# A change to a kernel

A Trainium2 kernel in raw Bass. Each change is traced through the code before it is run; then its result is given, and at the end why.

## The inputs

From the reference program:

~~~python
D_MODEL = 1024
BATCH = 1
SEQ = 512
DEPTH = 2
DEC_BATCH = 8
DEC_SEQ = 8
PAST_LEN = 2048
PAGE_SIZE = 128
HEAD_DIM = 64
MIX_WIDTH = D_MODEL
NSA_HEADS = 8
NSA_KV_HEADS = 2
NSA_GROUP = NSA_HEADS // NSA_KV_HEADS
NSA_WIDTH = NSA_HEADS * HEAD_DIM
KV_W = NSA_KV_HEADS * HEAD_DIM
CONV_CH = MIX_WIDTH - NSA_WIDTH
N_BRANCH = 3
CMP_BLOCK = 32
CMP_STRIDE = 16
CMP_HIDDEN = 128
SEL_BLOCK = 64
N_SELECT = 16
WINDOW = 512
CONV_WIDTH = 31
D_FF = 2816
FFN_CONV_WIDTH = 3
ROPE_THETA = 10000.0
EPS = 1e-6
Q_BLOCK = 128
GATE_COLS = NSA_HEADS * N_BRANCH
IN_COLS = NSA_WIDTH + 6 * KV_W + GATE_COLS + 2 * CONV_CH
kernel_name = "hymba_nsa_conformer_convffn_step"
~~~

The reference program's inputs, by name, type and shape:

~~~text
x_prompt: float32 [1, 512, 1024]
x_sample: float32 [8, 8, 1024]
cache_k_cmp: float32 [2, 160, 128, 2, 64]
cache_v_cmp: float32 [2, 160, 128, 2, 64]
cache_k_slc: float32 [2, 160, 128, 2, 64]
cache_v_slc: float32 [2, 160, 128, 2, 64]
state_k_win: float32 [2, 8, 512, 2, 64]
state_v_win: float32 [2, 8, 512, 2, 64]
state_conv: float32 [2, 8, 30, 512]
state_ffn_conv: float32 [2, 8, 2, 2816]
page_table: int32 [8, 16]
attn_norm: float32 [2, 1024]
w_in: float32 [2, 1024, 2328]
q_norm: float32 [2, 64]
k_norm: float32 [2, 3, 64]
kc_norm: float32 [2, 64]
cmp_pos: float32 [2, 32, 64]
cmp_w1_k: float32 [2, 2048, 128]
cmp_w2_k: float32 [2, 128, 64]
cmp_w1_v: float32 [2, 2048, 128]
cmp_w2_v: float32 [2, 128, 64]
conv_w: float32 [2, 31, 512]
conv_b: float32 [2, 512]
conv_ln_g: float32 [2, 512]
conv_ln_b: float32 [2, 512]
w_out: float32 [2, 1024, 1024]
ffn_norm: float32 [2, 1024]
w_up: float32 [2, 1024, 5632]
ffn_conv_w: float32 [2, 3, 2816]
ffn_conv_b: float32 [2, 2816]
w_down: float32 [2, 2816, 1024]
~~~

## The kernel

This version passes the check below. Parts that the changes do not touch are left out, as marked.

~~~python
from collections import defaultdict
from contextlib import ExitStack
import concourse.bass as bass
import numpy as np
from concourse import mybir
F32 = mybir.dt.float32
BF16 = mybir.dt.bfloat16
I32 = mybir.dt.int32
U32 = mybir.dt.uint32
ALU = mybir.AluOpType
ACT = mybir.ActivationFunctionType
X = mybir.AxisListType.X
ds = bass.ds
P = 128
DM, SEQ, DEPTH, DB, DS, PAST, PAGE = 1024, 512, 2, 8, 8, 2048, 128
HD, NH, NKV, G = 64, 8, 2, 4
CC = 512
DFF = 2816
WIN, CW, FW = 512, 31, 3
NSEL, SELB = 16, 64
CH = 128
EPS = 1e-6
SCALE = HD ** -0.5
NEG = -1e30
NS = DB * DS
NT = SEQ + NS
HN = NT // 2
KD = DM // P
CT = CC // P
FT = DFF // P
QKVC = NH * HD + 6 * NKV * HD + 3 * NH
NCH = 4
CHW = QKVC // NCH
TT = [(0, P), (1, P), (2, P), (3, P), (4, NS)]
NPOOL = DB * (PAST // PAGE) * 5 // 4
CHUNK = 16
NPAIR = CHUNK // 2
NCS = (PAST - 32) // CHUNK + 1
NCP = (SEQ - 32) // CHUNK + 1
NBLK = PAST // SELB
NCAND = NBLK - 2
NPICK = NSEL - 3
XSEG = CW - 1 + DS
XS0 = CW - 1 + SEQ
XW = XS0 + DB * XSEG
FSEG = FW - 1 + DS
FS0 = FW - 1 + SEQ
FWD = FS0 + DB * FSEG
FO_W = FWD - (FW - 1)
KVB = NH * HD
GB0 = KVB + 6 * P
def host_tables():
# ... lines 53 to 80 left out
    lower = np.tile((np.arange(NCAND)[None, :] < np.arange(NCAND)[:, None]).astype(f).reshape(1, -1), (64, 1))
# ... lines 82 to 87 left out
TAIL = XW - XS0
def host_layouts(a):
# ... lines 90 to 101 left out
    def cols(name, n):
        return a[name].reshape(DEPTH, n, P).transpose(0, 2, 1)
# ... lines 104 to 115 left out
    def blocks(name):
        return a[name].reshape(DEPTH, NPOOL, 8, 8, 2, NKV, HD).transpose(0, 1, 4, 6, 2, 3, 5)
    kvc = np.stack([blocks("cache_k_cmp"), blocks("cache_v_cmp")], 5).reshape(DEPTH, NPOOL, P, 256)
    ksT = a["cache_k_slc"].reshape(DEPTH, NPOOL, 8, 16, NKV, HD).transpose(0, 1, 4, 5, 3, 2).reshape(DEPTH, NPOOL, P, P)
    kwT = a["state_k_win"].reshape(DEPTH, DB, P, 4, NKV, HD).transpose(0, 1, 4, 5, 3, 2).reshape(DEPTH, DB, P, WIN)
    return {"x": xT, "w_qkv": qkv.reshape(DEPTH, NCH, P, KD * CHW), "w_glu": glu.reshape(DEPTH, 2 * CT, P, KD * P),
            "w_out": w_out.reshape(DEPTH, KD, P, KD * P), "w_up": w_up.reshape(DEPTH, 2 * FT, P, KD * P),
            "w_down": w_down.reshape(DEPTH, KD, P, FT * P), "w1": w1.reshape(DEPTH, P, 4096), "par": par,
            "hist": hist.reshape(DEPTH, P, CT * TAIL), "kvc": kvc, "ksT": ksT, "kwT": kwT,
            "cache_v_slc": a["cache_v_slc"], "state_k_win": a["state_k_win"], "state_v_win": a["state_v_win"],
            "page_table": a["page_table"]}
def build(nc, I, O):
    ctx = ExitStack()
    with ctx:
        def sb(name, shape, dt=F32):
            return ctx.enter_context(nc.sbuf_tensor(name, shape, dt))
        xT = sb("xT", [P, KD, NT])
        catT = sb("catT", [P, KD, NT])
        XC = sb("XC", [P, CT, XW])
        WR = sb("WR", [P, 4, KD, P])
        rA = sb("rA", [P, KD * NT])
        rB = sb("rB", [P, 2 * FT * P])
        rC = sb("rC", [P, FT * NT])
# ... lines 139 to 143 left out
        seen = sb("seen", [P, 4])
        winm = sb("winm", [64, WIN])
        newm = sb("newm", [64, DS])
        ov = sb("ov", [P, NCAND])
# ... lines 148 to 152 left out
        MS = sb("MS", [P, 5 * 14])
        RS = sb("RS", [P, 5 * 14])
        KM = sb("KM", [P, 4])
        nhalf = sb("nhalf", [P, 14])
        KN = sb("KN", [P, P])
        QB = sb("QB", [P, DB, 64])
        GR = sb("GR", [64, DB * 3])
        st = sb("st", [P, 2 * 16])
        MX = sb("MX", [64, P + 64])
# ... lines 162 to 167 left out
        ps = ctx.enter_context(nc.psum_tensor("ps", [P, 8, 512], F32))
        PV, FP = par[:, PV0:FP0], par[:, FP0:GN0]
        Gn, kcg, w2 = par[:, GN0:KG0], par[:, KG0:W20], par[:, W20:PARW]
        hT = rA[:, :].rearrange("p (k n) -> p k n", k=KD)
        WD = rB[:, :].rearrange("p (s n) -> p s n", s=2)
        Z = rC[:, 0:5 * QKVC].rearrange("p (t c) -> p t c", t=5)
        o = 5 * QKVC
        QT = rC[:, o:o + G * NT].rearrange("p (g n) -> p g n", g=G)
        o += G * NT
        KT = rC[:, o:o + 2 * NT].rearrange("p (b n) -> p b n", b=2)
# ... lines 178 to 181 left out
        CX = [rC[:, o + 254 * i:o + 254 * (i + 1)] for i in range(2)]
        CG = [rC[:, o + 508 + 254 * i:o + 508 + 254 * (i + 1)] for i in range(2)]
        o += 1728
        KcT = [rC[:, o + P * i:o + P * (i + 1)] for i in range(3)]
        Vc = [rC[:, o + P * (3 + i):o + P * (4 + i)] for i in range(3)]
        thl = [rC[:, 4096 + 576 * i:4672 + 576 * i] for i in range(2)]
        DG = rD[:, 0:CW * P]
        kvc = [rD[:, 0:4096], rC[:, 0:4096]]
        actT = rC[:, :].rearrange("p (f n) -> p f n", f=FT)
        lowf = catT[0:64, 0:2, :].rearrange("p k n -> p (k n)")[:, 0:NCAND * NCAND]
        SQ = [rA[:, 896 * i:896 * (i + 1)] for i in range(2)]
        R1, R2 = rA[:, 1792:2688], rA[:, 2688:3584]
        PTX = [rA[:, 3584 + 512 * i:4096 + 512 * i] for i in range(2)]
        PB = [rA[:, 1056 * i:1056 * (i + 1)] for i in range(2)]
        PT = [rA[:, 2112 + 1152 * i:2112 + 1152 * (i + 1)].rearrange("p (k n) -> p k n", k=9) for i in range(2)]
        S = rA[0:64, 0:2704]
        KwT, vwin = rA[:, 2704:3216], rA[:, 3216:3728]
        VN = rA[0:DS, 3728:3984]
        ksT, vsl = rB[:, 0:2048], rB[:, 2048:4096]
        PTS = rB[:, 4096:4096 + 23 * 64].rearrange("p (k n) -> p k n", k=23)
        w1 = [rD[:, 4096 + 2048 * i:6144 + 2048 * i].rearrange("p (j m) -> p j m", j=16) for i in range(2)]
        sq2 = [rD[:, 576 * i:576 * (i + 1)] for i in range(2)]
        nrs = rD[:, 1152:1728]
        gth = [rD[:, 2304 + 576 * i:2880 + 576 * i] for i in range(2)]
        GBf = [rD[:, 594 * i:594 * (i + 1)] for i in range(2)]
        gcf = [rD[:, 1188 + 594 * i:1782 + 594 * i] for i in range(2)]
        thf = [rD[:, 2376 + 594 * i:2970 + 594 * i] for i in range(2)]
        upf = [rD[:, 3564 + 576 * i:4140 + 576 * i] for i in range(2)]
        FS = rD[:, 4716:4716 + FT * 18].rearrange("p (f n) -> p f n", f=FT)
        gates_dram = nc.dram_tensor("gates_scratch", (NS, 24), F32, kind="Internal").ap()
        names = ("x_in0 x_in1 x_in2 x_in3 const_in pages_in const_ok idx_made setup par_in hist_in w1_in uc_out "
                 "wr_in0 wr_in1 wr_in2 wr_in3 wd_in0 wd_in1 unit_made z_made z_kept down_made sq_made sq_summed mu_made "
                 "var_made std_made h_made glu_gate glu_done conv_made diag_made pe_conv_made pe_conv_kept mu_taken "
                 "ln_made ln_tanh conv_done head_sq head_ms head_rs qk_done kv_out gates_out gates_in tr_made tr_kept "
                 "posb_made posb_kept kv_in xt_tr xt_cp hid_made cmp_in cmp_half cmp_th cmp_g cmp_out kn_sq kn_ms kn_rs kn_made "
                 "kct_made kct_kept vct_kept sc_made masked exped p_ready pt_made pt_kept o_made o_kept ks_in vs_in "
                 "win_in pv_done qb_made small_made slc_made win_made cmp_max cmp_exp pc_ready pct_made pct_kept "
                 "imp_made w_masked s_masked s_exped s_ready st_made st_kept s_kept x_upd ff_kept gb_ready gc_done "
                 "fs_saved ff_tanh act_done gb_zero ff_out y_out bulk_out dve_step").split()
        sh = {n: ctx.enter_context(nc.semaphore(n)) for n in names}
        def counter():
            seen_of = defaultdict(int)
            def count(name, k=1):
                seen_of[name] += k
                return sh[name], seen_of[name]
            return seen_of, count
        def halves(ap):
            return ap.rearrange("p (a n) -> p a n", a=2)
        def flat(ap):
            return ap.rearrange("p a n -> p (a n)")
        block = ctx.enter_context(nc.Block())
        @block.sync
        def _(sp):
            seen_of, count = counter()
            def ring(s, src):
                seen_of["unit_made"] += 1
                if seen_of["unit_made"] > 4:
                    sp.wait_ge(sh["unit_made"], seen_of["unit_made"] - 4)
                sp.dma_start(flat(WR[:, s]), src).then_inc(sh[f"wr_in{s}"], 16)
            def qkv(l, ch):
                sp.dma_start(WD[:, ch % 2, 0:KD * CHW], I["w_qkv"][l, ch]).then_inc(sh[f"wd_in{ch % 2}"], 16)
            def pages(b):
                return [sp.value_load(pgs[0:1, b * 16 + g:b * 16 + g + 1], min_val=0, max_val=NPOOL - 1) for g in range(16)]
            def fetch_cmp(l, b):
                for g, page in enumerate(pages(b)):
                    sp.dma_start(kvc[b % 2][:, 256 * g:256 * (g + 1)],
                                 I["kvc"][l, ds(page, 1)].rearrange("a p e -> (a p) e")).then_inc(sh["kv_in"], 16)
            def fetch_keys(l, b):
                for g, page in enumerate(pages(b)):
                    sp.dma_start(ksT[:, P * g:P * (g + 1)],
                                 I["ksT"][l, ds(page, 1)].rearrange("a p e -> (a p) e")).then_inc(sh["ks_in"], 16)
            def down(l, m):
                sp.dma_start(WD[:, m % 2], I["w_down"][l, m]).then_inc(sh[f"wd_in{m % 2}"], 16)
            for i in range(4):
                sp.dma_start(xT[:, 2 * i:2 * i + 2, :], I["x"][:, 2 * i:2 * i + 2, :]).then_inc(sh[f"x_in{i}"], 16)
            sp.dma_start(pgs[:, :], I["page_table"].rearrange("b m -> (b m)").rearrange("(a n) -> a n", a=1)).then_inc(sh["pages_in"], 16)
            for l in range(DEPTH):
                for s in range(4):
                    ring(s, I["w_glu"][l, s])
                if l:
                    sp.wait_ge(*count("down_made", KD))
# ... lines 263 to 267 left out
                for s in range(4):
                    ring(s, I["w_glu"][l, 4 + s])
                for ch in range(2, NCH):
                    sp.wait_ge(*count("z_made", 5))
                    qkv(l, ch)
                sp.wait_ge(*count("z_made", 10))
                sp.wait_ge(*count("glu_done", CT))
                sp.dma_start(O["uc"][l], XC[:, :, SEQ:XW]).then_inc(sh["uc_out"], 16)
                for s in range(4):
                    ring(s, I["w_out"][l, s])
                sp.wait_ge(sh["pages_in"], 16)
                sp.wait_ge(*count("pe_conv_made"))
                fetch_cmp(l, 0)
                fetch_keys(l, 0)
                sp.wait_ge(*count("conv_made", CT - 1))
                sp.wait_ge(*count("uc_out", 16))
                if l + 1 < DEPTH:
                    sp.dma_start(XC[:, :, XS0:XW], I["hist"][l + 1].rearrange("p (c n) -> p c n", c=CT)).then_inc(sh["hist_in"], 16)
                sp.wait_ge(*count("o_kept", 32))
                sp.wait_ge(*count("kv_out", 16 * 12))
                sp.wait_ge(*count("gates_out", 16))
                sp.wait_ge(*count("hid_made", 4))
                fetch_cmp(l, 1)
                for b in range(DB):
                    seen_of["pv_done"] += 1
                    if seen_of["pv_done"] > 1:
                        sp.wait_ge(sh["pv_done"], seen_of["pv_done"] - 1)
                    sp.dma_start(KwT, I["kwT"][l, b]).then_inc(sh["win_in"], 16)
                    sp.dma_start(vwin, I["state_v_win"][l, b].rearrange("(p j) h d -> p (j h d)", j=4)).then_inc(sh["win_in"], 16)
                    sp.dma_start(VN[:, 0:P], O["s_v_slc"][l, b].rearrange("s h d -> s (h d)")).then_inc(sh["win_in"], 16)
                    sp.dma_start(VN[:, P:2 * P], O["s_v_win"][l, b, WIN - DS:WIN].rearrange("s h d -> s (h d)")).then_inc(sh["win_in"], 16)
                    sp.wait_ge(*count("slc_made"))
                    if b + 1 < DB:
                        fetch_keys(l, b + 1)
                        sp.wait_ge(*count("hid_made", 2))
                    if b + 2 < DB:
                        fetch_cmp(l, b + 2)
                sp.wait_ge(sh["pv_done"], seen_of["pv_done"])
                for m in range(2):
                    down(l, m)
                for s in range(4):
                    ring(s, I["w_out"][l, 4 + s])
                for n in range(2 * FT):
                    ring(n % 4, I["w_up"][l, n])
                if l + 1 < DEPTH:
                    sp.wait_ge(*count("act_done", FT))
                    sp.dma_start(par[:, :], I["par"][l + 1]).then_inc(sh["par_in"], 16)
                for m in range(2, KD):
                    sp.wait_ge(sh["down_made"], l * KD + m - 1)
                    down(l, m)
# ... lines 318 to 322 left out
        def _(pool):
            seen_of, count = counter()
            pool.memset(ones[:, :], 1.0).then_inc(sh["const_ok"], 1)
            pool.memset(nhalf[:, :], -0.5).then_inc(sh["const_ok"], 1)
            pool.memset(flat(QB[:, :, :]), 0.0).then_inc(sh["const_ok"], 1)
            pool.memset(XC[:, :, 0:CW - 1], 0.0).then_inc(sh["const_ok"], 1)
            pool.wait_ge(sh["const_ok"], 4)
            pool.wait_ge(sh["idx_made"], 3)
            def gather(dst, src, col, sem):
                off = bass.IndirectOffsetOnAxis(ap=col, axis=0)
                pool.indirect_dma_start(dst, None, src, off).then_inc(sh[sem], 16)
            def chunks(l, b):
                return idx[:, l * DB + b:l * DB + b + 1]
            def gather_values(l, b):
                gather(vsl, I["cache_v_slc"].rearrange("l n (c j) h d -> (l n c) (j h d)", j=CHUNK), chunks(l, b), "vs_in")
            def key_rsqrt(nb):
                pool.wait_ge(*count("kn_ms"))
                pool.tensor_tensor(KM[0:nb, 2:4], KM[0:nb, 0:2], nhalf[0:nb, 0:2], ALU.pow).then_inc(sh["kn_rs"], 1)
            order = ("k_cmp", "v_cmp", "k_slc", "v_slc", "k_win", "v_win")
            def layer(l):
# ... lines 343 to 348 left out
                pool.wait_ge(*count("qk_done", 5))
                for n, name in enumerate(order):
                    pool.dma_start(O["p_" + name][l].rearrange("a (t p) h d -> p (a t) (h d)", p=P),
                                   Z[:, 0:4, KVB + n * P:KVB + (n + 1) * P]).then_inc(sh["kv_out"], 16)
                for n, name in enumerate(order):
                    src = Z[0:NS, 4, KVB + n * P:KVB + (n + 1) * P]
                    dst = O["s_" + name][l] if n < 4 else O["s_" + name][l, :, WIN - DS:WIN]
                    pool.dma_start(dst.rearrange("b s h d -> b s (h d)"), src).then_inc(sh["kv_out"], 16)
                pool.dma_start(gates_dram, Z[0:NS, 4, GB0:GB0 + 24]).then_inc(sh["gates_out"], 16)
# ... lines 358 to 363 left out
                if l == 0:
                    for d, s in (("s_k_win", "state_k_win"), ("s_v_win", "state_v_win")):
                        pool.dma_start(O[d].rearrange("l b w h d -> (l b) (w h d)")[:, 0:(WIN - DS) * P],
                                       I[s].rearrange("l b w h d -> (l b) (w h d)")[:, DS * P:WIN * P]).then_inc(sh["bulk_out"], 16)
                pool.wait_ge(*count("kv_out", 16 * 12))
                for b in range(DB - 1):
                    key_rsqrt(NCS)
                    pool.wait_ge(*count("pv_done"))
                    gather_values(l, b + 1)
                pool.wait_ge(*count("pv_done"))
                pool.wait_ge(*count("h_made", 2 * KD))
                for i in range(2):
# ... lines 376 to 391 left out
        def _(pe):
# ... lines 393 to 395 left out
            def square_sum(k, bank, bufs, n):
                pe.wait_ge(*count("sq_made"))
                for hf in range(2):
                    ins = mm(ps[:, bank + hf, 0:HN], ones[:, :], bufs[k % 2][:, hf * HN:(hf + 1) * HN], start=k == 0, stop=k == n - 1)
                ins.then_inc(sh["sq_summed"], 1)
            def unit(w, rhs, bank, K=KD, each=None):
                for k in range(K):
                    if each:
                        pe.wait_ge(*count(each))
                    for hf in range(2):
                        ins = mm(ps[:, bank + hf, 0:HN], w[:, k * P:(k + 1) * P], rhs[:, k, hf * HN:(hf + 1) * HN],
                                 start=k == 0, stop=k == K - 1)
                return ins
            def ring_unit(n, rhs, bank, each=None):
                pe.wait_ge(*count(f"wr_in{n % 4}", 16))
                return unit(flat(WR[:, n % 4]), rhs, bank, each=each)
            def glu(l):
                for n in range(2 * CT):
                    if n % 2 == 0 and n >= 4:
                        pe.wait_ge(*count("glu_done"))
                    ring_unit(n, hT, 2 * (n % 4), "h_made" if n == 0 else None).then_inc(sh["unit_made"], 1)
                pe.wait_ge(*count("glu_done", 2))
# ... lines 418 to 463 left out
            def second(n, nb, out, pick):
                pe.wait_ge(*count("cmp_g"))
                for h in range(2):
                    ins = mm(out[:, h * HD:(h + 1) * HD], pick(CG[n], h), w2[:, n * HD:(n + 1) * HD], start=True, stop=True)
                ins.then_inc(sh["cmp_out"], 1)
            def prompt_pick(cg, h):
                return cg[:, h * NCP:(h + 1) * NCP]
            def sample_pick(cg, h):
                return cg[:, 0:2 * NCS].rearrange("p (c h) -> p c h", h=2)[:, :, h]
            def keys_T(nb, bank):
                pe.wait_ge(*count("kn_made"))
                tr(ps[:, bank, 384:384 + nb], KN[0:nb, :], ident[0:nb, 0:nb]).then_inc(sh["kct_made"], 1)
            def prompt_compress(l):
# ... lines 477 to 480 left out
                for n in range(2):
                    pe.wait_ge(*count("xt_cp"))
                    xt = PTX[n].rearrange("p (j h r) -> p j h r", j=NPAIR, h=2)
                    for j in range(16):
                        ins = mm(ps[:, 4 + 3 * n, 0:2 * NCP].rearrange("p (h r) -> p h r", h=2), w1[n][:, j, :],
                                 xt[:, j % NPAIR, :, j // NPAIR:j // NPAIR + NCP], start=j == 0, stop=j == 15)
                    ins.then_inc(sh["hid_made"], 1)
                for n in range(2):
                    second(n, NCP, ps[0:NCP, 4 + 3 * n, 256:384], prompt_pick)
# ... lines 490 to 492 left out
            def hidden(b, n):
                src = kvc[b % 2]
                if n == 0:
                    pe.wait_ge(*count("kv_in", 256))
                for j in range(16):
                    o = n * 16 + (j % NPAIR) * 2
                    rhs = src.rearrange("p (c e) -> p c e", e=32)[:, j // NPAIR:j // NPAIR + NCS, o:o + 2]
                    ins = mm(ps[:, 4 + 3 * n, 0:2 * NCS].rearrange("p (c h) -> p c h", h=2), w1[n][:, j, :], rhs,
                             start=j == 0, stop=j == 15)
                ins.then_inc(sh["hid_made"], 1)
            def sample_second(n):
                second(n, NCS, ps[0:NCS, 4 + 3 * n, 256:384], sample_pick)
            def prompt(l):
                def scores(u):
                    g, h, t = u // 8, u // 4 % 2, u % 4
                    if u >= 1:
                        pe.wait_ge(*count("masked"))
                    n = (t + 1) * P
                    hp = slice(HD * h, HD * (h + 1))
                    q = QT[hp, g, t * P:(t + 1) * P]
                    mm(ps[:, u % 2, 0:n], q, KT[hp, 0, 0:n], start=True, stop=True)
                    mm(ps[:, 2 + u % 2, 0:n], q, KT[hp, 1, 0:n], start=True, stop=True)
                    mm(ps[:, 4, 64 * (u % 2):64 * (u % 2) + NCP], q, KcT[2][hp, 0:NCP], start=True, stop=True).then_inc(sh["sc_made"], 1)
                def turn_p(u):
                    t = u % 4
                    pb = PB[u % 2]
                    pe.wait_ge(*count("p_ready"))
                    for e, (o, cnt) in enumerate(((0, t + 1), (512, t + 1), (1024, 1))):
                        seen_of["pt_kept"] += 1
                        if seen_of["pt_kept"] > 2:
                            pe.wait_ge(sh["pt_kept"], seen_of["pt_kept"] - 2)
                        for k in range(cnt):
                            w = P if e < 2 else NCP
                            ins = tr(ps[0:w, 6 + (3 * u + e) % 2, k * P:(k + 1) * P], pb[:, o + k * P:o + k * P + w], ident[:, :])
                        ins.then_inc(sh["pt_made"], 1)
                def weigh(u, base):
                    t = u % 4
                    pt = PT[u % 2]
                    pe.wait_ge(sh["pt_kept"], base + 3 * u + 3)
                    seen_of["o_kept"] += 1
                    if seen_of["o_kept"] > 1:
                        pe.wait_ge(sh["o_kept"], seen_of["o_kept"] - 1)
                    out = ps[:, 5, (u % 2) * P:(u % 2 + 1) * P]
                    for k in range(t + 1):
                        mm(out, Z[:, k, KVB + 3 * P:KVB + 4 * P], pt[:, k, :], start=k == 0, stop=False)
                        mm(out, Z[:, k, KVB + 5 * P:KVB + 6 * P], pt[:, 4 + k, :], start=False, stop=False)
                    mm(out, Vc[2][0:NCP, :], pt[0:NCP, 8, :], start=False, stop=True).then_inc(sh["o_made"], 1)
                base = seen_of["pt_kept"]
                scores(0)
# ... lines 542 to 551 left out
            def decode(l):
                rows = ps[0:64]
                def selected(b, n):
                    return mm(rows[:, n, :].rearrange("p (t g s) -> p t g s", t=4, g=16), QB[:, b, :],
                              ksT.rearrange("p (g t s) -> p t g s", g=16, t=16)[:, 4 * n:4 * n + 4], start=True, stop=True)
                pe.wait_ge(*count("qb_made"))
                for b in range(DB):
                    new = slice(SEQ + b * DS, SEQ + (b + 1) * DS)
                    pe.wait_ge(*count("ks_in", 256))
                    selected(b, 0)
                    selected(b, 1)
                    if b:
                        pe.wait_ge(*count("vct_kept"))
                        pe.wait_ge(*count("kct_kept"))
                    mm(rows[:, 7, 0:DS], QB[:, b, :], KT[:, 0, new], start=True, stop=True)
                    mm(rows[:, 7, DS:2 * DS], QB[:, b, :], KT[:, 1, new], start=True, stop=True)
                    mm(rows[:, 5, 16:16 + NCS], QB[:, b, :], KcT[b % 2][:, 0:NCS], start=True, stop=True).then_inc(sh["small_made"], 1)
                    pe.wait_ge(*count("win_in", 64))
                    mm(rows[:, 6, :], QB[:, b, :], KwT, start=True, stop=True).then_inc(sh["win_made"], 1)
                    selected(b, 2)
                    seen_of["s_kept"] += 1
                    if seen_of["s_kept"] > 1:
                        pe.wait_ge(sh["s_kept"], seen_of["s_kept"] - 1)
                    selected(b, 3).then_inc(sh["slc_made"], 1)
                    pe.wait_ge(*count("pc_ready"))
                    mm(ps[0:NCS, 5, 256:320], S[:, 2576:2576 + NCS], grp[:, :], start=True, stop=True).then_inc(sh["pct_made"], 1)
                    pe.wait_ge(*count("pct_kept"))
                    mm(rows[:, 5, 320:320 + NCAND], PcT[0:NCS, :], ov[0:NCS, :], start=True, stop=True).then_inc(sh["imp_made"], 1)
                    if b + 1 < DB:
                        hidden(b + 1, 0)
                        hidden(b + 1, 1)
# ... lines 583 to 587 left out
                            o, w = ((j * P, P) if j < 16 else (2056 + (j - 16) * P, P) if j < 20
                                    else (2048, DS) if j == 20 else (2568, DS) if j == 21 else (2576, NCS))
                            ins = tr(out[0:w], S[:, o:o + w], ident[0:64, 0:64])
                        ins.then_inc(sh["st_made"], 1)
                    if b + 1 < DB:
                        sample_second(0)
                    pe.wait_ge(*count("st_kept", 3))
                    pe.wait_ge(*count("vs_in", 16))
                    out = ps[:, 3, 0:64]
                    for j in range(16):
                        mm(out, vsl[:, j * P:(j + 1) * P], PTS[:, j, :], start=j == 0, stop=False)
                    for j in range(4):
                        mm(out, vwin[:, j * P:(j + 1) * P], PTS[:, 16 + j, :], start=False, stop=False)
                    for n in range(2):
                        mm(out, VN[:, n * P:(n + 1) * P], PTS[0:DS, 20 + n, :], start=False, stop=False)
                    mm(out, Vc[b % 2][0:NCS, :], PTS[0:NCS, 22, :], start=False, stop=True).then_inc(sh["pv_done"], 1)
                    if b + 1 < DB:
                        sample_second(1)
                        keys_T(NCS, 4)
                pe.wait_ge(sh["s_kept"], seen_of["s_kept"])
                pe.wait_ge(*count("conv_done", 4))
            def mix(l):
                for n in range(KD):
                    if n >= 3:
                        pe.wait_ge(*count("x_upd"))
                    ring_unit(n, catT, 2 * (n % 3)).then_inc(sh["unit_made"], 1)
                    if n:
                        square_sum(n - 1, 6, sq2, KD)
                square_sum(KD - 1, 6, sq2, KD)
                pe.wait_ge(*count("x_upd", 3))
            def expand(l):
                for n in range(2 * FT):
                    if n >= 4:
                        pe.wait_ge(*count("ff_kept"))
                    ring_unit(n, hT, 2 * (n % 4), "h_made" if n == 0 else None).then_inc(sh["unit_made"], 1)
                pe.wait_ge(*count("ff_kept", 4))
                pe.wait_ge(*count("fs_saved", FT))
            def contract(l):
                last = l == DEPTH - 1
                for m in range(KD):
# ... lines 628 to 630 left out
                    if m == 0:
                        for f in range(FT):
                            pe.wait_ge(*count("act_done"))
                            for hf in range(2):
                                ins = mm(ps[:, hf, 0:HN], WD[:, 0, f * P:(f + 1) * P], actT[:, f, hf * HN:(hf + 1) * HN],
                                         start=f == 0, stop=f == FT - 1)
                    else:
# ... lines 638 to 668 left out
        def _(act):
            seen_of, count = counter()
            def copy(out, in_):
                return act.activation(out, in_, ACT.Copy)
            act.dma_start(par[:, :], I["par"][0]).then_inc(sh["par_in"], 16)
            act.dma_start(XC[:, :, XS0:XW], I["hist"][0].rearrange("p (c n) -> p c n", c=CT)).then_inc(sh["hist_in"], 16)
            for dst, name in ((ident, "c_ident"), (rope, "c_rope"), (causal, "c_causal"), (cmpm, "c_cmpm"),
                              (seen, "c_seen"), (winm, "c_winm"), (newm, "c_newm"), (ov, "c_ov"), (sub, "c_sub"), (grp, "c_grp")):
# ... lines 677 to 679 left out
            def square(k, buf, src):
                if k >= 2:
                    act.wait_ge(*count("sq_summed"))
                act.activation(buf[k % 2], src, ACT.Square).then_inc(sh["sq_made"], 1)
            def root(v):
                act.wait_ge(*count("var_made"))
                act.activation(v, v, ACT.Sqrt).then_inc(sh["std_made"], 1)
            def glu(l):
                for c in range(CT):
                    act.wait_ge(*count("unit_made", 2))
                    if c >= 2:
                        act.wait_ge(*count("glu_done"))
                    b0 = 4 * (c % 2) + 2
                    act.activation(halves(gth[c % 2]), ps[:, b0:b0 + 2, 0:HN], ACT.Tanh, scale=0.5).then_inc(sh["glu_gate"], 1)
                act.wait_ge(*count("glu_done", 2))
            def head_squares(t, m):
                if t >= 2:
                    act.wait_ge(*count("qk_done"))
                zt = Z[0:m, t, :]
                act.activation(zt[:, GB0:GB0 + 24], zt[:, GB0:GB0 + 24], ACT.Tanh, scale=0.5)
                act.activation(SQ[t % 2][0:m, 0:512], zt[:, 0:512], ACT.Square)
                act.activation(SQ[t % 2][0:m, 512:896].rearrange("p (j n) -> p j n", j=3),
                               zt[:, KVB:KVB + 6 * P].rearrange("p (j x n) -> p j x n", j=3, x=2)[:, :, 0, :], ACT.Square).then_inc(sh["head_sq"], 1)
            def middle(l):
# ... lines 704 to 716 left out
                act.activation(catT[:, KD - 1, 0:SEQ], ps[:, 0, :], ACT.Identity, bias=PV[:, wcol + CW:wcol + CW + 1])
                act.activation(catT[:, KD - 1, SEQ:NT], ps[:, 1, 0:NS], ACT.Identity, bias=PV[:, wcol + CW:wcol + CW + 1]).then_inc(sh["pe_conv_kept"], 1)
                head_squares(*TT[2])
                for c in range(CT):
# ... lines 721 to 740 left out
            def tanhed(n, nb):
                act.wait_ge(*count("cmp_in"))
                act.activation(CG[n][:, 0:2 * nb], CG[n][:, 0:2 * nb], ACT.Tanh, scale=0.7978845608028654).then_inc(sh["cmp_th"], 1)
            def keys_squared(nb):
                act.wait_ge(*count("cmp_out"))
                act.activation(KN[0:nb, :], ps[0:nb, 4, 256:384], ACT.Square).then_inc(sh["kn_sq"], 1)
            def values_kept(nb, to):
                act.wait_ge(*count("cmp_out"))
                copy(to[0:nb, :], ps[0:nb, 7, 256:384]).then_inc(sh["vct_kept"], 1)
            def keys_kept(nb, to):
                act.wait_ge(*count("kct_made"))
                copy(to[:, 0:nb], ps[:, 4, 384:384 + nb]).then_inc(sh["kct_kept"], 1)
            def compress(nb, to):
                tanhed(0, nb)
                tanhed(1, nb)
                keys_squared(nb)
                values_kept(nb, Vc[to])
                keys_kept(nb, KcT[to])
            def prompt(l):
                def exps(u):
                    t = u % 4
                    act.wait_ge(*count("masked"))
                    c = 16 * (u % 2)
                    for e, (o, w) in enumerate(((1024, NCP), (0, (t + 1) * P), (512, (t + 1) * P))):
                        pb = PB[u % 2][:, o:o + w]
                        ins = act.activation(pb, pb, ACT.Exp, bias=st[:, c + 3 + e:c + 4 + e], scale=SCALE,
                                             accum_out=st[:, c + 6 + e:c + 7 + e])
                    ins.then_inc(sh["exped"], 1)
                def turned_p(u):
                    t = u % 4
                    for e, (o, cnt, w) in enumerate(((0, t + 1, P), (4, t + 1, P), (8, 1, NCP))):
                        act.wait_ge(*count("pt_made"))
                        copy(PT[u % 2][0:w, o:o + cnt, :],
                             ps[0:w, 6 + (3 * u + e) % 2, 0:cnt * P].rearrange("p (k n) -> p k n", n=P)).then_inc(sh["pt_kept"], 1)
                def out_kept(u):
                    g, h, t = u // 8, u // 4 % 2, u % 4
                    act.wait_ge(*count("o_made"))
                    hp = slice(HD * h, HD * (h + 1))
                    copy(catT[hp, g, t * P:(t + 1) * P], ps[hp, 5, (u % 2) * P:(u % 2 + 1) * P]).then_inc(sh["o_kept"], 1)
# ... lines 780 to 795 left out
            def decode(l):
                for b in range(DB):
                    act.wait_ge(*count("cmp_max"))
                    sc = S[:, 2576:2576 + NCS]
                    act.activation(sc, ps[0:64, 5, 16:16 + NCS], ACT.Exp, bias=st[0:64, 1:2], scale=SCALE, accum_out=st[0:64, 2:3]).then_inc(sh["cmp_exp"], 1)
                    act.wait_ge(*count("w_masked"))
                    act.activation(S[:, 2056:2576], S[:, 2056:2576], ACT.Exp, bias=st[0:64, 15:16], scale=SCALE, accum_out=st[0:64, 17:18])
                    act.wait_ge(*count("pct_made"))
                    copy(PcT[0:NCS, :], ps[0:NCS, 5, 256:320]).then_inc(sh["pct_kept"], 1)
                    act.wait_ge(*count("s_masked"))
                    act.activation(S[:, 0:2056], S[:, 0:2056], ACT.Exp, bias=st[0:64, 14:15], scale=SCALE, accum_out=st[0:64, 16:17]).then_inc(sh["s_exped"], 1)
                    if b + 1 < DB:
                        tanhed(0, NCS)
                    for e in range(3):
                        act.wait_ge(*count("st_made"))
                        if e < 2:
                            copy(PTS[:, 8 * e:8 * e + 8, :], ps[:, e, :].rearrange("p (k n) -> p k n", n=64)).then_inc(sh["st_kept"], 1)
                        else:
                            copy(PTS[:, 16:20, :], ps[:, 2, 0:256].rearrange("p (k n) -> p k n", n=64))
                            copy(PTS[0:DS, 20:22, :], ps[0:DS, 2, 256:384].rearrange("p (k n) -> p k n", n=64))
                            copy(PTS[0:NCS, 22, :], ps[0:NCS, 2, 384:448]).then_inc(sh["st_kept"], 1)
                    if b + 1 < DB:
                        tanhed(1, NCS)
                        keys_squared(NCS)
                    act.wait_ge(*count("pv_done"))
                    for h in range(2):
                        hp = slice(HD * h, HD * (h + 1))
# ... lines 823 to 850 left out
            def squares(ready):
                for k in range(KD):
                    ready(k)
                    square(k, sq2, xT[:, k, :])
                act.wait_ge(*count("sq_summed", 2))
                root(nrs)
            def x_loaded(k):
                if k % 2 == 0:
                    act.wait_ge(*count(f"x_in{k // 2}", 16))
            def x_updated(k):
                act.wait_ge(*count("x_upd"))
# ... lines 862 to 874 left out
        def _(dve):
            tt, ts, stt = dve.tensor_tensor, dve.tensor_scalar, dve.scalar_tensor_tensor
            seen_of, count = counter()
            def step(ins):
                ins.then_inc(sh["dve_step"], 1)
                dve.wait_ge(*count("dve_step"))
            def setup():
                dve.wait_ge(sh["const_in"], 16 * 12)
                dve.wait_ge(sh["const_ok"], 4)
                ts(idx[:, 0:DB], pgi[:, :], float(PAGE // CHUNK), sub[:, 0:1], ALU.mult, ALU.add).then_inc(sh["setup"], 1)
                dve.memset(MX[:, P:P + 32], 0.0).then_inc(sh["idx_made"], 1)
                dve.tensor_copy(lower[:, :], lowf).then_inc(sh["idx_made"], 1)
                dve.wait_ge(sh["setup"], 1)
                ts(idx[:, DB:2 * DB], idx[:, 0:DB], float(NPOOL * PAGE // CHUNK), None, ALU.add).then_inc(sh["idx_made"], 1)
            def rstd(bank, width, out):
                ts(halves(out), ps[:, bank:bank + 2, 0:HN], 1.0 / width, EPS, ALU.mult, ALU.add).then_inc(sh["var_made"], 1)
                dve.wait_ge(*count("std_made"))
                step(dve.reciprocal(out, out))
            def norm(which):
                dve.wait_ge(*count("sq_summed", KD))
                rstd(6, DM, nrs)
                for k in range(KD):
                    stt(hT[:, k, :], xT[:, k, :], PV[:, 8 * which + k:8 * which + k + 1], nrs, ALU.mult, ALU.mult).then_inc(sh["h_made"], 1)
# ... lines 898 to 928 left out
            def head_means(t):
                m = TT[t][1]
                dve.wait_ge(*count("head_sq"))
                ms = MS[0:m, 14 * t:14 * t + 14]
                step(dve.tensor_reduce(ms, SQ[t % 2][0:m, :].rearrange("p (h d) -> p h d", h=14), X, ALU.add))
                ts(ms, ms, 1.0 / HD, EPS, ALU.mult, ALU.add).then_inc(sh["head_ms"], 1)
# ... lines 935 to 989 left out
            def gelu_in(n, nb):
                dve.wait_ge(*count("hid_made"))
                x, g = CX[n][:, 0:2 * nb], CG[n][:, 0:2 * nb]
                step(ts(x, ps[:, 4 + 3 * n, 0:2 * nb], posb[:, n:n + 1], None, ALU.add))
                step(stt(g, x, 0.044715, x, ALU.mult, ALU.mult))
                stt(g, g, 1.0, x, ALU.add, ALU.mult).then_inc(sh["cmp_in"], 1)
                dve.wait_ge(*count("cmp_in"))
                ts(x, x, 0.5, None, ALU.mult).then_inc(sh["cmp_half"], 1)
            def gelu_out(n, nb):
                x, g = CX[n][:, 0:2 * nb], CG[n][:, 0:2 * nb]
                dve.wait_ge(*count("cmp_half"))
                dve.wait_ge(*count("cmp_th"))
                stt(g, g, 1.0, x, ALU.add, ALU.mult).then_inc(sh["cmp_g"], 1)
            def key_norm(nb):
                dve.wait_ge(*count("kn_sq"))
                kn = KN[0:nb, :].rearrange("p (h d) -> p h d", h=2)
                step(dve.tensor_reduce(KM[0:nb, 0:2], kn, X, ALU.add))
                ts(KM[0:nb, 0:2], KM[0:nb, 0:2], 1.0 / HD, EPS, ALU.mult, ALU.add).then_inc(sh["kn_ms"], 1)
                dve.wait_ge(*count("kn_rs"))
                step(tt(kn, ps[0:nb, 4, 256:384].rearrange("p (h d) -> p h d", h=2), KM[0:nb, 2:4].unsqueeze(2).to_broadcast([nb, 2, HD]), ALU.mult))
                tt(kn, kn, kcg[0:nb, :].unsqueeze(1).to_broadcast([nb, 2, HD]), ALU.mult).then_inc(sh["kn_made"], 1)
            def compress(nb):
                gelu_in(0, nb)
                gelu_out(0, nb)
                gelu_in(1, nb)
                gelu_out(1, nb)
                key_norm(nb)
# ... lines 1017 to 1031 left out
                def weight(u):
                    g, h, t, c, pb = u // 8, u // 4 % 2, u % 4, 16 * (u % 2), PB[u % 2]
                    dve.wait_ge(*count("exped"))
                    r = st[:, c + 6:c + 9]
                    step(ts(r, r, 1e-30, None, ALU.max))
                    step(dve.reciprocal(r, r))
                    step(tt(r, r, Z[:, t, GB0 + 12 * h + 3 * g:GB0 + 12 * h + 3 * g + 3], ALU.mult))
                    n = (t + 1) * P
                    for e, (o, w) in enumerate(((1024, NCP), (0, n), (512, n))):
                        ins = ts(pb[:, o:o + w], pb[:, o:o + w], st[:, c + 6 + e:c + 7 + e], None, ALU.mult)
                    ins.then_inc(sh["p_ready"], 1)
# ... lines 1043 to 1053 left out
            def decode(l):
# ... lines 1055 to 1059 left out
                for h in range(2):
                    hp = slice(HD * h, HD * (h + 1))
                    for g in range(G):
                        ins = dve.tensor_copy(QB[hp, :, 32 * h + 8 * g:32 * h + 8 * g + 8],
                                              QT[hp, g, SEQ:NT].rearrange("p (b i) -> p b i", b=DB))
                ins.then_inc(sh["qb_made"], 1)
                dve.wait_ge(*count("gates_in", 128))
                for b in range(DB):
                    dve.wait_ge(*count("small_made"))
                    step(dve.tensor_reduce(s[:, 0:1], ps[0:64, 5, 16:16 + NCS], X, ALU.max))
                    ts(s[:, 1:2], s[:, 0:1], -SCALE, None, ALU.mult).then_inc(sh["cmp_max"], 1)
                    dve.wait_ge(*count("win_made"))
                    for o, w, src, m, c in ((2048, DS, ps[0:64, 7, 0:DS], newm, 8), (2056, WIN, ps[0:64, 6, :], winm, 9),
                                            (2568, DS, ps[0:64, 7, DS:2 * DS], newm, 10)):
# ... lines 1074 to 1076 left out
                    ts(s[:, 15:16], s[:, 13:14], -SCALE, None, ALU.mult).then_inc(sh["w_masked"], 1)
                    dve.wait_ge(*count("cmp_exp"))
                    step(ts(s[:, 3:4], s[:, 2:3], 1e-30, None, ALU.max))
                    step(dve.reciprocal(s[:, 3:4], s[:, 3:4]))
                    ts(sc, sc, s[:, 3:4], None, ALU.mult).then_inc(sh["pc_ready"], 1)
                    dve.wait_ge(*count("imp_made"))
                    step(dve.tensor_copy(impv[:, 0:NCAND], ps[0:64, 5, 320:320 + NCAND]))
# ... lines 1084 to 1094 left out
                    step(dve.tensor_copy(MX[:, 0:P].rearrange("p (n e) -> p n e", e=4), MX[:, P:P + 32].unsqueeze(2).to_broadcast([64, 32, 4])))
                    dve.wait_ge(*count("slc_made"))
                    for n in range(4):
                        ins = dve.tensor_tensor_reduce(S[:, n * 512:(n + 1) * 512].rearrange("p (j n) -> p j n", j=4),
# ... lines 1099 to 1118 left out
            def mix(l):
                dve.wait_ge(*count("unit_made", 2 * CT))
                for n in range(KD):
                    dve.wait_ge(*count("unit_made"))
                    xm = halves(xT[:, n, :])
                    b0 = 2 * (n % 3)
                    tt(xm, xm, ps[:, b0:b0 + 2, 0:HN], ALU.add).then_inc(sh["x_upd"], 1)
# ... lines 1126 to 1143 left out
            def contract(l):
                for m in range(KD):
                    dve.wait_ge(*count("down_made"))
                    xm = halves(xT[:, m, :])
                    b0 = 2 * (m % 2)
                    tt(xm, xm, ps[:, b0:b0 + 2, 0:HN], ALU.add).then_inc(sh["x_upd"], 1)
# ... lines 1150 to 1165 left out
PK, SK, SW = (DEPTH, 1, SEQ, NKV, HD), (DEPTH, DB, DS, NKV, HD), (DEPTH, DB, WIN, NKV, HD)
OUTS = [("y", (P, KD, NT)), ("p_k_cmp", PK), ("p_v_cmp", PK), ("p_k_slc", PK),
# ... lines 1168 to 1170 left out
def kernel(**inputs):
# ... lines 1172 to 1174 left out
    arrays, I, O = {}, {}, {}
    laid = host_layouts({n: np.asarray(a) for n, a in inputs.items()})
    laid["chunk_pages"] = np.repeat(laid["page_table"], PAGE // CHUNK, 1).T
    for name, a in list(host_tables().items()) + list(laid.items()):
        a = np.ascontiguousarray(a)
        arrays["in_" + name] = a
        I[name] = nc.dram_tensor("in_" + name, a.shape, mybir.dt.from_np(a.dtype), kind="ExternalInput").ap()
    for name, shape in OUTS:
        O[name] = nc.dram_tensor("out_" + name, shape, F32, kind="ExternalOutput").ap()
# ... lines 1184 to 1196 left out
~~~

## The check

Each version is built for the chip and then run in the instruction-level simulator with its race detector on. The run must end, and the outputs must be finite and agree with the reference within bounds. A version can fail by a data race, a semaphore race, a deadlock, NaN or inf, wrong values, a read of memory that it has not written, or a refusal by the build. The simulator fills memory that was never written with NaN and refuses most reads of bytes that still belong to an earlier tile. The race detector takes semaphore waits and drains, with what follows from them, as order. Queue order serves between TensorE's matmuls and transposes, except in the row-tile case below; on another engine it does not order a compute instruction's write after an earlier compute instruction's read, whatever the distance. It also counts as data races, when nothing orders them, two engines on one PSUM bank and 32-partition quadrant, reads included; two matmuls from different row tiles of one tiling mode into one bank and quadrant; and two Pool instructions in which different Q7 cores both read or both write the same 16 partitions, the cores being counted from each operand's start partition. A wait on an engine's compute instruction covers its earlier compute instructions. Most reads of SBUF or PSUM bytes last written under another tensor's name are refused, padding included.

## Change 1, to the kernel above

~~~diff
--- before.py
+++ after.py
@@ -195,8 +195,9 @@
         PB = [rA[:, 1056 * i:1056 * (i + 1)] for i in range(2)]
         PT = [rA[:, 2112 + 1152 * i:2112 + 1152 * (i + 1)].rearrange("p (k n) -> p k n", k=9) for i in range(2)]
         S = rA[0:64, 0:2704]
-        KwT, vwin = rA[:, 2704:3216], rA[:, 3216:3728]
-        VN = rA[0:DS, 3728:3984]
+        KwT = [rA[:, 2704:3216], XC[:, 0, CW - 1:XS0]]
+        vwin = [rA[:, 3216:3728], XC[:, 1, CW - 1:XS0]]
+        VN = [rA[0:DS, 3728:3984], XC[0:DS, 2, CW - 1:CW - 1 + 2 * P]]
         ksT, vsl = rB[:, 0:2048], rB[:, 2048:4096]
         PTS = rB[:, 4096:4096 + 23 * 64].rearrange("p (k n) -> p k n", k=23)
         w1 = [rD[:, 4096 + 2048 * i:6144 + 2048 * i].rearrange("p (j m) -> p j m", j=16) for i in range(2)]
@@ -215,7 +216,7 @@
                  "ln_made ln_tanh conv_done head_sq head_ms head_rs qk_done kv_out gates_out gates_in tr_made tr_kept "
                  "posb_made posb_kept kv_in xt_tr xt_cp hid_made cmp_in cmp_half cmp_th cmp_g cmp_out kn_sq kn_ms kn_rs kn_made "
                  "kct_made kct_kept vct_kept sc_made masked exped p_ready pt_made pt_kept o_made o_kept ks_in vs_in "
-                 "win_in pv_done qb_made small_made slc_made win_made cmp_max cmp_exp pc_ready pct_made pct_kept "
+                 "win_in0 win_in1 pv_done qb_made small_made slc_made win_made cmp_max cmp_exp pc_ready pct_made pct_kept "
                  "imp_made w_masked s_masked s_exped s_ready st_made st_kept s_kept x_upd ff_kept gb_ready gc_done "
                  "fs_saved ff_tanh act_done gb_zero ff_out y_out bulk_out dve_step").split()
         sh = {n: ctx.enter_context(nc.semaphore(n)) for n in names}
@@ -242,12 +243,18 @@
                 sp.dma_start(WD[:, ch % 2, 0:KD * CHW], I["w_qkv"][l, ch]).then_inc(sh[f"wd_in{ch % 2}"], 16)
             def pages(b):
                 return [sp.value_load(pgs[0:1, b * 16 + g:b * 16 + g + 1], min_val=0, max_val=NPOOL - 1) for g in range(16)]
-            def fetch_cmp(l, b):
-                for g, page in enumerate(pages(b)):
+            def fetch_cmp(l, b, at):
+                for g, page in enumerate(at):
                     sp.dma_start(kvc[b % 2][:, 256 * g:256 * (g + 1)],
                                  I["kvc"][l, ds(page, 1)].rearrange("a p e -> (a p) e")).then_inc(sh["kv_in"], 16)
-            def fetch_keys(l, b):
-                for g, page in enumerate(pages(b)):
+            def fetch_window(l, b):
+                q = b % 2
+                sp.dma_start(KwT[q], I["kwT"][l, b]).then_inc(sh[f"win_in{q}"], 16)
+                sp.dma_start(vwin[q], I["state_v_win"][l, b].rearrange("(p j) h d -> p (j h d)", j=4)).then_inc(sh[f"win_in{q}"], 16)
+                sp.dma_start(VN[q][:, 0:P], O["s_v_slc"][l, b].rearrange("s h d -> s (h d)")).then_inc(sh[f"win_in{q}"], 16)
+                sp.dma_start(VN[q][:, P:2 * P], O["s_v_win"][l, b, WIN - DS:WIN].rearrange("s h d -> s (h d)")).then_inc(sh[f"win_in{q}"], 16)
+            def fetch_keys(l, b, at):
+                for g, page in enumerate(at):
                     sp.dma_start(ksT[:, P * g:P * (g + 1)],
                                  I["ksT"][l, ds(page, 1)].rearrange("a p e -> (a p) e")).then_inc(sh["ks_in"], 16)
             def down(l, m):
@@ -277,8 +284,9 @@
                     ring(s, I["w_out"][l, s])
                 sp.wait_ge(sh["pages_in"], 16)
                 sp.wait_ge(*count("pe_conv_made"))
-                fetch_cmp(l, 0)
-                fetch_keys(l, 0)
+                first = pages(0)
+                fetch_cmp(l, 0, first)
+                fetch_keys(l, 0, first)
                 sp.wait_ge(*count("conv_made", CT - 1))
                 sp.wait_ge(*count("uc_out", 16))
                 if l + 1 < DEPTH:
@@ -287,22 +295,23 @@
                 sp.wait_ge(*count("kv_out", 16 * 12))
                 sp.wait_ge(*count("gates_out", 16))
                 sp.wait_ge(*count("hid_made", 4))
-                fetch_cmp(l, 1)
+                fetch_window(l, 0)
+                later = pages(1)
+                fetch_cmp(l, 1, later)
                 for b in range(DB):
-                    seen_of["pv_done"] += 1
-                    if seen_of["pv_done"] > 1:
-                        sp.wait_ge(sh["pv_done"], seen_of["pv_done"] - 1)
-                    sp.dma_start(KwT, I["kwT"][l, b]).then_inc(sh["win_in"], 16)
-                    sp.dma_start(vwin, I["state_v_win"][l, b].rearrange("(p j) h d -> p (j h d)", j=4)).then_inc(sh["win_in"], 16)
-                    sp.dma_start(VN[:, 0:P], O["s_v_slc"][l, b].rearrange("s h d -> s (h d)")).then_inc(sh["win_in"], 16)
-                    sp.dma_start(VN[:, P:2 * P], O["s_v_win"][l, b, WIN - DS:WIN].rearrange("s h d -> s (h d)")).then_inc(sh["win_in"], 16)
-                    sp.wait_ge(*count("slc_made"))
+                    if b:
+                        sp.wait_ge(*count("pv_done"))
                     if b + 1 < DB:
-                        fetch_keys(l, b + 1)
+                        fetch_window(l, b + 1)
+                        sp.wait_ge(*count("slc_made"))
+                        fetch_keys(l, b + 1, later)
+                    if b + 2 < DB:
+                        later = pages(b + 2)
                         sp.wait_ge(*count("hid_made", 2))
-                    if b + 2 < DB:
-                        fetch_cmp(l, b + 2)
-                sp.wait_ge(sh["pv_done"], seen_of["pv_done"])
+                        fetch_cmp(l, b + 2, later)
+                sp.wait_ge(*count("slc_made"))
+                sp.wait_ge(*count("hid_made", 2))
+                sp.wait_ge(*count("pv_done"))
                 for m in range(2):
                     down(l, m)
                 for s in range(4):
@@ -566,8 +575,8 @@
                     mm(rows[:, 7, 0:DS], QB[:, b, :], KT[:, 0, new], start=True, stop=True)
                     mm(rows[:, 7, DS:2 * DS], QB[:, b, :], KT[:, 1, new], start=True, stop=True)
                     mm(rows[:, 5, 16:16 + NCS], QB[:, b, :], KcT[b % 2][:, 0:NCS], start=True, stop=True).then_inc(sh["small_made"], 1)
-                    pe.wait_ge(*count("win_in", 64))
-                    mm(rows[:, 6, :], QB[:, b, :], KwT, start=True, stop=True).then_inc(sh["win_made"], 1)
+                    pe.wait_ge(*count(f"win_in{b % 2}", 64))
+                    mm(rows[:, 6, :], QB[:, b, :], KwT[b % 2], start=True, stop=True).then_inc(sh["win_made"], 1)
                     selected(b, 2)
                     seen_of["s_kept"] += 1
                     if seen_of["s_kept"] > 1:
@@ -597,9 +606,9 @@
                     for j in range(16):
                         mm(out, vsl[:, j * P:(j + 1) * P], PTS[:, j, :], start=j == 0, stop=False)
                     for j in range(4):
-                        mm(out, vwin[:, j * P:(j + 1) * P], PTS[:, 16 + j, :], start=False, stop=False)
+                        mm(out, vwin[b % 2][:, j * P:(j + 1) * P], PTS[:, 16 + j, :], start=False, stop=False)
                     for n in range(2):
-                        mm(out, VN[:, n * P:(n + 1) * P], PTS[0:DS, 20 + n, :], start=False, stop=False)
+                        mm(out, VN[b % 2][:, n * P:(n + 1) * P], PTS[0:DS, 20 + n, :], start=False, stop=False)
                     mm(out, Vc[b % 2][0:NCS, :], PTS[0:NCS, 22, :], start=False, stop=True).then_inc(sh["pv_done"], 1)
                     if b + 1 < DB:
                         sample_second(1)
~~~

### Trace

1. The hunks in diff order.
   - Aliases: `KwT`, `vwin` and `VN` become pairs. Slot 0 keeps `rA`; slot 1 is `XC` channels 0, 1 and 2 from column `CW - 1`.
   - Names: `win_in` is split into `win_in0` and `win_in1`.
   - SP helpers: `fetch_cmp` and `fetch_keys` take loaded page numbers `at`; `fetch_window` is new.
   - SP before decode: `first = pages(0)` serves both fetches.
   - SP decode loop: window 0 is fetched early and window b+1 inside trip b; `later` is carried between trips, and the `pv_done`, `slc_made` and `hid_made` waits move.
   - PE: the window score and the weighted sum index `b % 2`, and the wait uses `win_in{b % 2}`.

2. Shapes. XS0 = 30 + 512 = 542, so `CW - 1:XS0` is 30:542, or 512 columns. XW = 542 + 8·38 = 846, so these columns are inside a channel row. `KwT[1]` is [128, 512] fp32 in SBUF. It is a legal moving operand, and its output `rows[:, 6, :]` is 512 fp32, exactly one PSUM bank as before. `vwin[1][:, j*P:(j+1)*P]` reaches column 512 of 512. `VN[1]` is [8, 256] at partitions 0 to 7, matching `PTS[0:DS, ...]`, which also starts at partition 0. The DMA destinations step partitions in dim 0 only, and the last dim is contiguous, as the Trainium skill's DMA page requires. No SBUF is added.

3. Could a slot 1 DMA overwrite XC while the convolution still reads it? The first such write is `fetch_window(l, 1)` in trip b = 0. Before it SP has passed `pe_conv_made`, then `conv_made` with CT - 1 = 3, then `uc_out` 16, then `o_kept` 32. The `uc_out` transfer reads columns 512:846 and overlaps 512:542; its full 16 has been waited for. The DVE and PE convolution bodies are left out. The printed waits count one PE channel and three others, which matches four channels and the PE result in `catT[:, KD - 1, ...]`. A wait on a compute instruction covers that engine's earlier compute instructions. What the hidden bodies read after those increments cannot be seen.

4. Does the hist transfer collide? It writes `XC[:, :, XS0:XW]`, columns 542:846, while windows write 30:542. These are disjoint. The zeros in columns 0:30, set once by Pool, are also outside the window, so the left padding survives into layer 1.

5. Does layer 1's GLU write of XC race with decode's reads? The last slot 1 reader is b = 7, whose final matmul increments `pv_done`. PE then runs mix, expand, contract and layer 1's glu, which increments `unit_made`. The GLU result uses those PSUM products, and ACT's gate waits on `unit_made`. PE itself waited for every `win_in1` completion, so a consumer ordered after PE is ordered after the DMAs too. The DVE glu body is left out, but it has to follow the PE products it multiplies. Conversely, layer 1's slot 1 writes follow that layer's `glu_done` and convolution waits on SP. All XC bytes keep the tensor name XC.

6. Slot 0 at the start of decode: `rA` 2704:3984 overlaps `PT` (2112:4416) and part of `PTX`. `fetch_window(l, 0)` comes after `o_kept` 32. Each `o_kept` is ACT's copy of a weighted result, so PE's reads of PT for u = 31 have ended. The `kv_out` 192 wait is ahead of the reads of `O["s_v_slc"]` and the last eight rows of `O["s_v_win"]`. The bulk copy writes only the first (WIN - DS)·P elements of each row, so it does not touch the rows read here.

7. Slot reuse by hand.
   - Trip 0: fetch window 1 into slot 1, with no prior user in this layer.
   - Trip 1: wait for `pv_done` 1, then fetch window 2 into slot 0; its last user b = 0 is finished.
   - Trip 4: wait for `pv_done` 4, meaning b = 3 has finished, then fetch window 5 into slot 1.
   - Trip 6: wait for 6, then fetch window 7 into slot 1, last used by b = 5.
   - Trip 7: wait for 7, no fetch.
   - After the loop: wait for 8.
   
   `pv_done` is on the matmul after the last ones reading vwin and VN, and KwT's matmul precedes it. The Trainium skill's tensor page states that matmuls complete in program order.

8. Can two windows in flight mix their counts? The DMA page warns against a semaphore shared by two flights. Windows b and b+1 use different semaphores. Window b+2 is issued only after `pv_done` for b, and PE had passed that parity's wait of 64 before it. Per layer each parity gets 4 fetches of 64, 256 in all, and PE counts 64, 128, 192 and 256; layer 1 continues to 512. The four DMAs inside one window are awaited as a full 64, so partial completion cannot satisfy the wait.

9. Moved counts. `slc_made`: seven waits in trips 0 to 6 plus one at the end give 8, as before. `hid_made`: 4 before the loop, six pairs in trips 0 to 5 and one pair after the loop give 18. PE produces 2 prompt and 2 for sample 0, if the hidden lines match the old wait of 4, plus 7·2, so 18. `pv_done` is 7 + 1 = 8. Layer 1 therefore starts aligned.

10. Does a dropped wait expose ksT or kvc? Keys for b+1 still follow `slc_made` of b, whose increment is on `selected(b, 3)`, the last reader. `fetch_cmp(b+2)` still follows `hid_made` for hidden(b+1), so kvc[b % 2] is free, and the shared `kv_in` has been consumed up to b+1 by PE's wait. Trip 6 lacks the `hid_made` wait but issues no kvc transfer; the pair after the loop precedes `down`. The rB reuse by `down` still follows all `pv_done`.

11. Can it stall? In trip 4 SP waits for `pv_done` of b = 3. PE needs for b = 3 window 3 (issued in trip 2), keys 3 (trip 2) and compressed pages 4 for hidden(4) (trip 2). All are already issued. Then `slc_made` of b = 4 needs keys 4 from trip 3 and window 4 from trip 3. Then `hid_made` for hidden(5) needs pages 5, issued in trip 3. No wait points forward. For b = 0, keys 0, window 0 and pages 1 precede the loop.

12. Do the carried page numbers match? `later = pages(1)` serves fetch_cmp 1 and then fetch_keys 1 in trip 0. Trip 0 then loads pages 2 for fetch_cmp 2, and trip 1 uses them for fetch_keys 2. Trip 5 loads pages 7 and trip 6 uses them. `first` serves sample 0 twice. The loads follow `pages_in`, and pgs is not rewritten in printed lines. Could registers run out? By use, 16 values are live, since old ones have no use after the next load; the old code also loaded 16 before using any. They now live across waits and window DMAs. If registers were held by Python binding instead, up to 48 could be held; the printed lines do not settle that.

13. Weighing. The riskiest new access is the slot 1 DMA into `XC[:, 0:3, 30:542]`; `sp.wait_ge(*count("conv_made", CT - 1))`, with `pe_conv_made` and `uc_out`, closes it ahead of decode. Counters, parity and page numbers balance over both layers. What remains is register pressure at build and hidden convolution reads. The forecast is a pass.

Verdict before the run: it passes the check (chance of passing: 85 in 100).

### Result

The version passed the check. It also gave the right result on a Trainium2 chip.

## Why change 1 passed

A near version failed with a semaphore race:

~~~text
SemaphoreRace: SP (I-628) increments semaphore 176:win_in from 64 to 80 and is not ordered after PE (I-7544)'s wait for it >= 64, which can be met by SP (I-400) (incremented it to 16), SP (I-401) (incremented it to 32), SP (I-402) (incremented it to 48), SP (I-403) (incremented it to 64) and also by SP (I-401) (incremented it to 32), SP (I-402) (incremented it to 48), SP (I-403) (incremented it to 64) and this update: on hardware the wait may pass after either.
~~~

From that version to this one:

~~~diff
--- before.py
+++ after.py
@@ -217,5 +217,5 @@
                  "posb_made posb_kept kv_in xt_tr xt_cp hid_made cmp_in cmp_half cmp_th cmp_g cmp_out kn_sq kn_ms kn_rs kn_made "
                  "kct_made kct_kept vct_kept sc_made masked exped p_ready pt_made pt_kept o_made o_kept ks_in vs_in "
-                 "win_in pv_done qb_made small_made slc_made win_made cmp_max cmp_exp pc_ready pct_made pct_kept "
+                 "win_in0 win_in1 pv_done qb_made small_made slc_made win_made cmp_max cmp_exp pc_ready pct_made pct_kept "
                  "imp_made w_masked s_masked s_exped s_ready st_made st_kept s_kept x_upd ff_kept gb_ready gc_done "
                  "fs_saved ff_tanh act_done gb_zero ff_out y_out bulk_out dve_step").split()
@@ -250,8 +250,8 @@
             def fetch_window(l, b):
                 q = b % 2
-                sp.dma_start(KwT[q], I["kwT"][l, b]).then_inc(sh["win_in"], 16)
-                sp.dma_start(vwin[q], I["state_v_win"][l, b].rearrange("(p j) h d -> p (j h d)", j=4)).then_inc(sh["win_in"], 16)
-                sp.dma_start(VN[q][:, 0:P], O["s_v_slc"][l, b].rearrange("s h d -> s (h d)")).then_inc(sh["win_in"], 16)
-                sp.dma_start(VN[q][:, P:2 * P], O["s_v_win"][l, b, WIN - DS:WIN].rearrange("s h d -> s (h d)")).then_inc(sh["win_in"], 16)
+                sp.dma_start(KwT[q], I["kwT"][l, b]).then_inc(sh[f"win_in{q}"], 16)
+                sp.dma_start(vwin[q], I["state_v_win"][l, b].rearrange("(p j) h d -> p (j h d)", j=4)).then_inc(sh[f"win_in{q}"], 16)
+                sp.dma_start(VN[q][:, 0:P], O["s_v_slc"][l, b].rearrange("s h d -> s (h d)")).then_inc(sh[f"win_in{q}"], 16)
+                sp.dma_start(VN[q][:, P:2 * P], O["s_v_win"][l, b, WIN - DS:WIN].rearrange("s h d -> s (h d)")).then_inc(sh[f"win_in{q}"], 16)
             def fetch_keys(l, b, at):
                 for g, page in enumerate(at):
@@ -576,5 +576,5 @@
                     mm(rows[:, 7, DS:2 * DS], QB[:, b, :], KT[:, 1, new], start=True, stop=True)
                     mm(rows[:, 5, 16:16 + NCS], QB[:, b, :], KcT[b % 2][:, 0:NCS], start=True, stop=True).then_inc(sh["small_made"], 1)
-                    pe.wait_ge(*count("win_in", 64))
+                    pe.wait_ge(*count(f"win_in{b % 2}", 64))
                     mm(rows[:, 6, :], QB[:, b, :], KwT[b % 2], start=True, stop=True).then_inc(sh["win_made"], 1)
                     selected(b, 2)
~~~

The change issues window b+1 while window b may still be unread. SP runs `fetch_window(l, 0)` before the loop and `fetch_window(l, 1)` in trip 0, with no wait on PE's use of window 0 between them. With one `win_in`, window 1's first 16 could stand in for a missing 16 of window 0, so PE's wait for 64 could pass before `KwT[0]`, `vwin[0]` or `VN[0]` had fully landed.

The near version's message names this. SP (I-628) takes `win_in` from 64 to 80, unordered after PE (I-7544)'s wait for 64, which I-400 to I-403 or I-401 to I-403 plus I-628 can meet. I-628 is likely window 1's first DMA. The Trainium skill's DMA page states the same danger on hardware: use one semaphore per in-flight slot.

Here `.then_inc(sh[f"win_in{q}"], 16)` pairs with `pe.wait_ge(*count(f"win_in{b % 2}", 64))`. Within a layer, a parity is reused only for window b+2, fetched in trip b+1 after `pv_done` of sample b, and PE passed that parity's wait before that sample's last matmul.

In the kernel before the change one `win_in` was enough: SP waited for the previous sample's `pv_done` before fetching the next window.

The trace in hindsight. Step 8 decided it: separate parities, full counts of 64, and reuse only after `pv_done`. Recounted per layer: 4 fetches of 64 per parity give 256; `slc_made` is 7 + 1 = 8; `hid_made` is 4 + 12 + 2 = 18; `pv_done` is 7 + 1 = 8.

Steps 3 and 5 rested on convolution and GLU bodies that are left out, and step 9's figure of 4 on hidden lines before decode. Step 12's 48 registers was a guess. The build and simulator pass settle the register doubt and the checker's view of the XC reuse; the chip run gave the right result.

To carry over. When a DMA prefetch is moved ahead of the consumer's wait, check that no increment a wait did not count can stand in for one it counted: each later increment of a slot's semaphore must be ordered after that wait or after the increments that the wait counted.
